# A change to a kernel

A Trainium2 kernel in Tile for eight cores. Each change is traced through the code before it is run; then its result is given, and at the end why.

## The inputs

From the reference program:

~~~python
D_MODEL = 1024
BATCH = 1
SEQ = 256
DEPTH = 2
N_A_LAYERS = DEPTH // 2
N_B_LAYERS = DEPTH - N_A_LAYERS
PLE_DIM = 256
NORM_EPS = 1e-6
GDN_HEADS = 8
GDN_HEAD_DIM = 128
GDN_KEY_DIM = GDN_HEADS * GDN_HEAD_DIM
GDN_VALUE_DIM = GDN_HEADS * GDN_HEAD_DIM
GDN_CONV = 4
GDN_CHUNK = 64
GDN_QKV_DIM = 2 * GDN_KEY_DIM + GDN_VALUE_DIM
GDN_IN_DIM = GDN_QKV_DIM + GDN_VALUE_DIM + 2 * GDN_HEADS
SB_Q_HEADS = 16
SB_KV_HEADS = 4
SB_GROUP = SB_Q_HEADS // SB_KV_HEADS
SB_HEAD_DIM = 64
SB_BLOCK = 128
MOE_GROUPS = 4
MOE_EXPERTS_PER_GROUP = 8
MOE_N_EXPERTS = MOE_GROUPS * MOE_EXPERTS_PER_GROUP
MOE_TOP_K = 2
MOE_D_EXPERT = 256
kernel_name = "yoco_gdn_stickbreak_hmoe"
~~~

The reference program's inputs, by name, type and shape, before any split over the cores:

~~~text
x: bfloat16 [1, 256, 1024]
p: bfloat16 [2, 1, 256, 256]
attn_norm: bfloat16 [2, 1024]
moe_norm: bfloat16 [2, 1024]
ple_norm: bfloat16 [2, 1024]
gdn_w_in: bfloat16 [1, 1024, 4112]
gdn_conv: bfloat16 [1, 4, 3072]
gdn_a_log: bfloat16 [1, 8]
gdn_dt_bias: bfloat16 [1, 8]
gdn_o_norm: bfloat16 [1, 128]
gdn_w_out: bfloat16 [1, 1024, 1024]
kv_norm: bfloat16 [1024]
w_kv: bfloat16 [1024, 512]
sb_w_q: bfloat16 [1, 1024, 1024]
sb_w_out: bfloat16 [1, 1024, 1024]
moe_w_group: bfloat16 [2, 1024, 4]
moe_b_group: bfloat16 [2, 4]
moe_w_expert: bfloat16 [2, 1024, 32]
moe_b_expert: bfloat16 [2, 32]
moe_w_gate: bfloat16 [2, 4, 8, 1024, 256]
moe_w_up: bfloat16 [2, 4, 8, 1024, 256]
moe_w_down: bfloat16 [2, 4, 8, 256, 1024]
ple_w_gate: bfloat16 [2, 1024, 1024]
ple_w_proj: bfloat16 [2, 256, 1024]
final_norm: bfloat16 [1024]
~~~

## The kernel

This version passes the check below. Parts that the changes do not touch are left out, as marked.

~~~python
import math
import concourse.bass as bass
from concourse import mybir
from concourse.masks import make_identity
BF = mybir.dt.bfloat16
HF = mybir.dt.float16
F32 = mybir.dt.float32
I32 = mybir.dt.int32
AF = mybir.ActivationFunctionType
OP = mybir.AluOpType
AX = mybir.AxisListType
ET = mybir.EngineType
ALL = ("core_a", "core_b", "hbm")
# ... lines 14 to 20 stand in the diff
    moe = (None, ("core_a", "core_b"), "hbm", None, None)
    col = (None, None, ALL)
    return {
        "moe_w_gate": moe,
        "moe_w_up": moe,
# ... lines 26 to 37 left out
def kernel(tc, ins, outs):
    nc = tc.nc
    V, S, G, T, SY = nc.vector, nc.scalar, nc.gpsimd, nc.tensor, nc.sync
    out = outs[0]
    with (
        tc.sbuf_pool(name="w", bufs=1) as W,
        tc.sbuf_pool(name="a", bufs=1) as A,
# ... lines 45 to 51 stand in the diff
            n = 512 if dt == F32 else 1024
            return PS.tile([128, n], dt, name="bank", tag="bank", bufs=6)
        def acc_bank():
            return PS.tile([128, 512], F32, name="acc", tag="acc", bufs=2)
        x_sb = D.tile([128, 2, 1024], BF, name="x_sb")
# ... lines 57 to 61 left out
        S.dma_start(out=sm1[:], in_=ins["attn_norm"][0].rearrange("(k p) -> k p", p=128))
        w_in = D.tile([128, 4, 8, 128], BF, name="w_in")
        w_ab16 = D.tile([128, 8, 16], BF, name="w_ab16")
        S.dma_start(out=w_ab16[:], in_=wiv[:, :, 4096:4112])
        sc2 = D.tile([128, 2], BF, name="sc2")
        S.dma_start(out=sc2[:, 0:1], in_=ins["gdn_a_log"][0:1, :].broadcast_to([128, 1]))
        S.dma_start(out=sc2[:, 1:2], in_=ins["gdn_dt_bias"][0:1, :].broadcast_to([128, 1]))
        S.preload_act_table_set("natural_log_exp_and_others")
# ... lines 70 to 89 left out
        wr = [W.tile([128, 8, 36], BF, name=f"wr{l}") for l in range(2)]
        b_r = A.tile([1, 2, 36], BF, name="b_r")
        fn_b = A.tile([128, 128], BF, name="fn_b")
# ... lines 93 to 101 left out
        w_pg = [W.tile([128, 8, 128], BF, name=f"w_pg{l}") for l in range(2)]
# ... lines 103 to 105 left out
        w_so = W.tile([128, 8, 128], BF, name="w_so")
        gate_t = A.tile([1, 16], F32, name="gate_t")
        ngate = [0]
        def gate(ap):
            i = ngate[0]
            ngate[0] += 1
            SY.dma_start(out=gate_t[0:1, i : i + 1], in_=ap)
        def load_gu(l, js, parts=(0, 1)):
# ... lines 114 to 139 left out
        idf = A.tile([128, 128], F32, name="idf")
# ... lines 141 to 147 left out
        idb = A.tile([128, 128], BF, name="idb")
        V.tensor_copy(out=idb[:], in_=idf[:])
        idh = A.tile([128, 128], HF, name="idh")
        V.tensor_copy(out=idh[:], in_=idf[:])
        mhalf = A.tile([128, 2], F32, name="mhalf")
        V.memset(mhalf[:], -0.5)
        half = A.tile([128, 2], F32, name="half")
        V.memset(half[:], 0.5)
        onest = A.tile([128, 1], F32, name="onest")
        V.memset(onest[:], 1.0)
        m3_up = A.tile([128, 384], HF, name="m3_up")
# ... lines 159 to 164 left out
        ones_b = A.tile([128, 128], BF, name="ones_b")
        V.memset(ones_b[:], 1.0)
        negones_h = A.tile([128, 128], HF, name="negones_h")
        V.memset(negones_h[:], -1.0)
        pid_v = V.partition_id()
        def select(dst, src, cmp, fill, cm, step, base=0):
# ... lines 171 to 209 left out
        V.tensor_scalar(out=m_lo2[:], in0=m_lo[:], scalar1=NEG, scalar2=None, op0=OP.add)
        def evac(i, out_, in_):
            if i % 2 == 0:
                S.copy(out=out_, in_=in_)
            else:
                V.tensor_copy(out=out_, in_=in_)
        def dummy(n, w=512):
            p = bank()
            for _ in range(n):
                T.matmul(p[:, 0:w], lhsT=warm[:, 0:128], rhs=warm[:, 0:w], start=True, stop=True)
        def row_bcast(dst_psum, col):
            for a in range(2):
                T.matmul(
                    dst_psum[:, a * 128 : a * 128 + 128],
                    lhsT=col[:, a : a + 1].broadcast_to([128, 128]),
                    rhs=idf[:],
                    is_transpose=True,
                    start=True,
                    stop=True,
                )
# ... lines 230 to 232 left out
        V.scalar_tensor_tensor(
# ... lines 234 to 239 left out
            accum_out=ss0[:, 0:1],
        )
        S.activation(out=junk[:, 1], in_=x_sb[:, 1, :], func=AF.Square, accum_out=ss0[:, 1:2])
        psx = [bank(BF) for _ in range(4)]
        where = {0: (0, 0), 1: (0, 1), 2: (1, 0), 3: (1, 1), 4: (2, 0), 5: (2, 1), 6: (3, 0), 7: (3, 1)}
        ps = bank(BF)
        T.transpose(ps[:, 0:8], sm1[:], idb[0:8, 0:8])
        g0 = D.tile([128, 8], F32, name="g0")
        V.tensor_copy(out=g0[:], in_=ps[:, 0:8])
        korder = (0, 1, 4, 2, 3, 5, 6, 7)
        for a in range(2):
            for k in (0, 1, 4, 5, 2, 3, 6, 7):
                b_, i_ = where[k]
                c = i_ * 256 + a * 128
                T.transpose(psx[b_][:, c : c + 128], x_sb[:, a, k * 128 : k * 128 + 128], idb[:])
        ms0 = D.tile([128, 2], F32, name="ms0")
        rstd0 = D.tile([128, 2], F32, name="rstd0")
        xT = D.tile([128, 8, 256], HF, name="xT")
        def x_out(k):
            b_, i_ = where[k]
            src = psx[b_][:, i_ * 256 : i_ * 256 + 256]
# ... lines 261 to 266 left out
        V.tensor_scalar(out=ms0[:], in0=ss0[:], scalar1=1.0 / 1024, scalar2=EPS, op0=OP.mult, op1=OP.add)
        G.tensor_tensor(out=rstd0[:], in0=ms0[:], in1=mhalf[:], op=OP.pow)
# ... lines 269 to 271 left out
        V.tensor_copy(out=scf[:], in_=sc2[:])
# ... lines 273 to 288 left out
        prr = bank()
# ... lines 290 to 299 left out
        ps = bank(BF)
# ... lines 301 to 304 left out
        S.activation(out=nea[:], in_=scf[:, 0:1], func=AF.Exp)
        S.copy(out=rrow0[:], in_=prr[:, 0:256])
# ... lines 307 to 309 left out
        V.tensor_tensor(out=u[:, 0, :].unsqueeze(2), in0=pabv[:, :, bass.ds(pid_v, 1)], in1=rc, op=OP.mult)
# ... lines 311 to 318 left out
        V.tensor_scalar(out=u[:, 0, :], in0=u[:, 0, :], scalar1=scf[:, 1:2], scalar2=None, op0=OP.add)
        V.tensor_scalar(out=u[:, 1, :], in0=u[:, 1, :], scalar1=80.0, scalar2=None, op0=OP.min)
        V.tensor_copy(out=gc[:], in_=ps[:, 0:12])
        au = D.tile([128, 2], F32, name="au")
        S.activation(out=au[:], in_=u[:, 0, :], func=AF.Abs)
        S.activation(out=au[:], in_=au[:], func=AF.Exp, scale=-1.0)
        lu = D.tile([128, 2], F32, name="lu")
        S.activation(out=lu[:], in_=au[:], func=AF.Ln, bias=onest[:], scale=1.0)
        S.preload_act_table_set("exp_and_others")
        bi = D.tile([128, 2], F32, name="bi")
        S.activation(out=bi[:], in_=u[:, 1, :], func=AF.Exp)
# ... lines 330 to 341 left out
        def silu_th(p, name):
            th = D.tile([128, 256], F32, name=name + "_th")
# ... lines 344 to 353 left out
        V.scalar_tensor_tensor(out=sp[:], in0=u[:, 0, :], scalar=0.0, in1=lu[:], op0=OP.max, op1=OP.add)
        gst = D.tile([128, 2], F32, name="gst")
        V.tensor_scalar(out=gst[:], in0=sp[:], scalar1=nea[:], scalar2=-1.0, op0=OP.mult, op1=OP.mult)
# ... lines 357 to 369 left out
        V.tensor_copy(out=cols[:, 0, :], in_=pg[:, 0:2])
        V.tensor_scalar(out=cols[:, 1, :], in0=pg[:, 0:2], scalar1=-1.0, scalar2=None, op0=OP.mult)
        S.activation(out=ksq[:], in_=k2[:], func=AF.Square)
        V.tensor_scalar(out=bi[:], in0=bi[:], scalar1=-1.0, scalar2=-1.0, op0=OP.mult, op1=OP.add)
        def rowmat(dst, cs, masks):
            if masks is not None:
                T.matmul(dst, lhsT=idh[:], rhs=masks, start=True, stop=False)
            for i, c in enumerate(cs):
                T.matmul(
# ... lines 379 to 381 left out
                    is_transpose=True,
# ... lines 383 to 407 left out
        V.tensor_scalar(out=kn[:], in0=psk[:, 0:2], scalar1=4 * EPS, scalar2=None, op0=OP.add)
        V.reciprocal(out=s2[:], in_=s2[:])
        kq = D.tile([128, 2], F32, name="kq")
        G.tensor_tensor(out=kq[:], in0=kn[:], in1=half[:], op=OP.pow)
# ... lines 412 to 428 left out
        nl_incl = A.tile([128, 128], HF, name="nl_incl")
# ... lines 430 to 445 left out
        S.activation(out=e_out[:, 0:128], in_=pe_o[:, 0:128], func=AF.Exp, bias=cols[:, 0, 0:1])
        S.activation(out=e_out[:, 128:384], in_=pe_o[:, 128:384], func=AF.Exp, bias=cols[:, 0, 1:2])
        rs = D.tile([128, 2], F32, name="rs")
        V.scalar_tensor_tensor(out=rs[:], in0=kq[:], scalar=-0.5, in1=s2[:], op0=OP.mult, op1=OP.mult)
# ... lines 450 to 493 left out
        for a in range(2):
            S.activation(
# ... lines 496 to 498 left out
                scale=rs[:, a : a + 1],
# ... lines 500 to 524 left out
        py = bank()
# ... lines 526 to 534 left out
        S.copy(out=Y1[:], in_=py[:, 0:384])
        def apply(py, e, y):
            for b in range(2):
                T.matmul(py[:, ysl[b]], lhsT=idh[:], rhs=y[:, ysl[b]], start=True, stop=False)
                T.matmul(py[:, ysl[b]], lhsT=e[b], rhs=y[:, ysl[b]], start=False, stop=True)
        pz_ = acc_bank()
        def z_half(a):
            for k in range(8):
                T.matmul(
                    pz_[:, a * 128 : a * 128 + 128],
                    lhsT=xT[:, k, a * 128 : a * 128 + 128],
                    rhs=w_in[:, 3, k, :],
                    start=k == 0,
                    stop=k == 7,
                )
        E2 = D.tile([128, 2, 2, 128], HF, name="E2")
        Y2 = D.tile([128, 384], HF, name="Y2")
        S.activation(out=ea[:, 0:256], in_=pe_a[:, 0:256], func=AF.Exp, bias=cols[:, 1, 0:1])
        S.activation(out=ea[:, 256:384], in_=pe_a[:, 256:384], func=AF.Exp, bias=cols[:, 1, 1:2])
        p1 = [bank() for _ in range(2)]
        py = bank()
# ... lines 556 to 558 left out
        for b in range(2):
            T.matmul(p1[b][:, 0:128], lhsT=E1[:, b, 1], rhs=E1[:, b, 0], start=True, stop=True)
            T.matmul(p1[b][:, 128:256], lhsT=E1[:, b, 0], rhs=E1[:, b, 1], start=True, stop=True)
            evac(b, E2[:, b].rearrange("p i c -> p (i c)"), p1[b][:, 0:256])
        q_th = silu_th(pq, "q2")
# ... lines 564 to 569 stand in the diff
        p1 = bank()
# ... lines 571 to 584 stand in the diff
        qsq = D.tile([128, 256], BF, name="qsq")
# ... lines 586 to 613 stand in the diff
        T.matmul(po[1][:, 0:128], lhsT=MT[:], rhs=X[:, 0:128], start=False, stop=True)
# ... lines 615 to 621 stand in the diff
                out=junk[:, 0, a * 128 : a * 128 + 128],
                in_=po[a][:, 0:128],
                func=AF.Square,
# ... lines 625 to 639 stand in the diff
        for a in range(2):
            sl = slice(a * 128, a * 128 + 128)
            V.scalar_tensor_tensor(
# ... lines 643 to 705 stand in the diff
        w_q2 = W.tile([128, 8, 128], HF, name="w_q2")
        w_k2 = W.tile([128, 8, 2, 64], HF, name="w_k2")
        w_v2 = W.tile([128, 8, 64], HF, name="w_v2")
        def prep():
            ps = bank(BF)
            T.transpose(ps[:, 0:21], sm2[:], idb[0:21, 0:21])
            ps2 = bank()
            T.matmul(
                ps2[:, 0:72], lhsT=ones_b[0:1, :], rhs=b_r[:].rearrange("p l n -> p (l n)"), start=True, stop=True
            )
            V.tensor_copy(out=smT[:], in_=ps[:, 0:21])
            V.tensor_scalar(
                out=w_go2[:].rearrange("p k n -> p (k n)"),
                in0=w_go[:].rearrange("p k n -> p (k n)"),
                scalar1=smT[:, 20:21],
# ... lines 721 to 724 left out
            dummy(6)
        def fold_q():
            V.tensor_tensor(
                out=w_q2[:], in0=w_q[:], in1=smT[:, 0:8].unsqueeze(2).broadcast_to([128, 8, 128]), op=OP.mult
# ... lines 729 to 744 left out
        def embed(l):
            ps = bank(BF)
            for kk in range(2):
                for a in range(2):
                    T.transpose(
                        ps[:, kk * 256 + a * 128 : kk * 256 + a * 128 + 128],
                        p_sb[:, l, a, kk * 128 : kk * 128 + 128],
                        idb[:],
                    )
            pT = L.tile([128, 2, 256], HF, name=f"pT{l}", tag="pT")
            V.tensor_copy(out=pT[:].rearrange("p k t -> p (k t)"), in_=ps[:, 0:512])
# ... lines 756 to 765 left out
            e = L.tile([128, 256], HF, name=f"emb{l}", tag="emb")
            S.activation(out=e[:], in_=pe[:, 0:256], func=AF.Copy, scale=0.5)
            return e
        def moe(acc, l):
            nm_ = f"m{l}"
# ... lines 771 to 778 stand in the diff
                    load_d(0)
                    SY.dma_start(out=w_q[:], in_=ins["sb_w_q"][0].rearrange("(k p) n -> p k n", p=128))
# ... lines 781 to 819 stand in the diff
            V.tensor_tensor(
                out=d[:], in0=lg[:, :, 0:4], in1=gm[:].unsqueeze(2).broadcast_to([128, 2, 4]), op=OP.subtract
            )
            em = tl([128, 2, 4, 8], F32, "em")
            for a in range(2):
                V.scalar_tensor_tensor(
                    out=em[:, a],
                    in0=d[:, a].unsqueeze(2).broadcast_to([128, 4, 8]),
                    scalar=1e30,
                    in1=lg[:, a, 4:36].rearrange("p (g e) -> p g e", e=8),
                    op0=OP.mult,
                    op1=OP.add,
                )
            emf = em[:].rearrange("p a g e -> p a (g e)")
            mx = tl([128, 2, 8], F32, "mx")
            for a in range(2):
                V.max(out=mx[:, a, :], in_=emf[:, a])
            sel = tl([128, 2, 32], HF, "sel")
            V.tensor_tensor(out=sel[:], in0=emf, in1=mx[:, :, 1:2].broadcast_to([128, 2, 32]), op=OP.is_ge)
            pp = bank()
            dummy(1)
# ... lines 841 to 843 left out
            pos = tl([128, 2, 4], F32, "pos")
# ... lines 845 to 877 left out
            for f in range(2):
                for k in range(8):
                    for j in range(4):
                        T.matmul(
# ... lines 882 to 886 left out
                            tile_position=(0, 32 * j),
# ... lines 888 to 918 left out
            th = tl([128, 2, 128], F32, "th")
# ... lines 920 to 939 left out
            PWA = tl([128, 8, 256], HF, "PWA")
            yg = tl([128, 8, 128], HF, "yg")
            py = [bank() for _ in range(4)]
            for f in range(2):
                for q in range(4):
                    for j in range(4):
                        T.matmul(
# ... lines 947 to 951 left out
                            tile_position=(0, 32 * j),
                        )
            for q in range(4):
                evac(q, yg[:, q * 2 : q * 2 + 2, :].rearrange("p k d -> p (k d)"), py[q][:, 0:256])
            YA = tl([128, 8, 128], HF, "YA")
            with tc.collective(replica_groups=GROUPS, shared_outs=[PWA[:], YA[:]], sems=2) as cc:
                rp, ry = cc.sems
                ip = cc.remote_dma_broadcast_einops(PWA[:], PWT[:], remote_sem=rp, repeat="R p f -> S p R f")
                iy = cc.remote_dma_broadcast_einops(YA[:], yg[:], remote_sem=ry, rearrange="R p S f -> S p R f")
                cc.wait_inc(rp, ip, acquire=[PWA[:]])
                cc.wait_inc(ry, iy, acquire=[YA[:]])
            gate(yg[0:1, 7, 126:128].bitcast(F32))
            load_ple(l)
            if l == 1:
                SY.dma_start(out=fn_b[:], in_=ins["final_norm"].rearrange("(o n) -> o n", o=1).broadcast_to([128, 128]))
            dummy(3)
            cv = nc.values_load(cnti[0:1, 0:1], min_val=0, max_val=256)
            with tc.If(cv > SLOTS):
                yp = tl([128, 2, 1024], F32, "yp")
                V.memset(yp[:], 0.0)
                fgu = tl([128, 512], F32, "fgu")
                ft = tl([128, 256], F32, "ft")
                fh = tl([128, 256], HF, "fh")
                fhT = tl([128, 2, 128], HF, "fhT")
                with tc.For_i(0, 4, 1) as j:
                    for a in range(2):
                        pf = bank()
# ... lines 979 to 990 stand in the diff
                        )
                        V.tensor_tensor(out=ft[:], in0=ft[:], in1=fgu[:, 256:512], op=OP.mult)
                        V.tensor_tensor(
                            out=fh[:], in0=ft[:], in1=wl[:, a, bass.ds(j, 1)].broadcast_to([128, 256]), op=OP.mult
                        )
                        pt_ = bank(HF)
                        for f in range(2):
                            T.transpose(pt_[:, f * 128 : f * 128 + 128], fh[:, f * 128 : f * 128 + 128], idh[:])
                        V.tensor_copy(out=fhT[:].rearrange("p f s -> p (f s)"), in_=pt_[:, 0:256])
                        for half in range(2):
                            sl = slice(half * 512, half * 512 + 512)
                            pf = bank()
                            for f in range(2):
                                T.matmul(
                                    pf[:],
                                    lhsT=fhT[:, f],
                                    rhs=w_d[l][:, bass.ds(j, 1), f, sl].rearrange("p o d -> p (o d)"),
# ... lines 1008 to 1010 left out
                            V.tensor_tensor(out=yp[:, a, sl], in0=yp[:, a, sl], in1=pf[:], op=OP.add)
                yh = tl([128, 8, 2, 128], HF, "yh")
                V.tensor_copy(out=yh[:], in_=yp[:].rearrange("p a (s d) -> p s a d", s=8))
                PWAf = PWA[:]
                alltoall(PWAf, yh[:].rearrange("p s a d -> p s (a d)"))
                V.memset(YA[:], 0.0)
                V.tensor_reduce(
                    out=yp[:, 0, 0:256], in_=PWA[:].rearrange("p r f -> p f r"), axis=AX.X, op=OP.add
                )
                V.tensor_copy(out=YA[:, 0:2, :].rearrange("p r d -> p (r d)"), in_=yp[:, 0, 0:256])
# ... lines 1021 to 1042 stand in the diff
            es = []
            def during():
                dummy(2)
                es.append(embed(l))
                dummy(3)
                if l == 0:
                    fold_q()
            def loads():
# ... lines 1051 to 1082 stand in the diff
            fold_v()
            dummy(6)
        def at_loads():
# ... lines 1086 to 1174 stand in the diff
            for i in range(2):
# ... lines 1176 to 1205 stand in the diff
        late_pool.__exit__(None, None, None)
~~~

## The check

Each version is built for the chip and then run in the instruction-level simulator with its race detector on. The run must end, and the outputs must be finite and agree with the reference within bounds. A version can fail by a data race, a semaphore race, a deadlock, NaN or inf, wrong values, a read of memory that it has not written, or a refusal by the build. The simulator fills memory that was never written with NaN and refuses most reads of bytes that still belong to an earlier tile. Tile gives a tile its slot at its first write; tiles of one tag take their slots in the order in which the code first writes them, while other ready work may be reordered; a deadlock over slots is found when the kernel is built.

## Change 1, to the kernel above

~~~diff
--- before.py
+++ after.py
@@ -14,7 +14,7 @@
 GROUPS = [list(range(8))]
 EPS = 1e-6
 NEG = -30000.0
-PAY = 260
+PAY = 130
 SHIFT = 8192.0
 SLOTS = 32
 def input_shard_spec():
@@ -45,7 +45,7 @@
         tc.psum_pool(name="ps", bufs=6) as PS,
         tc.manual_schedule(),
     ):
-        o_all = A.tile([128, 8, 256], HF, name="o_all")
+        o_all = [A.tile([128, 8, 128], HF, name=f"o_all{a}") for a in range(2)]
         gd_pool = tc.sbuf_pool(name="gd", bufs=1)
         D = gd_pool.__enter__()
         def bank(dt=F32):
@@ -564,6 +564,10 @@
         apply(py, [E1[:, b, 1] for b in range(2)], Y1)
         S.copy(out=Y2[:], in_=py[:, 0:384])
         z_half(0)
+        r0h = D.tile([128, 2], F32, name="r0h")
+        V.tensor_scalar(out=r0h[:], in0=rstd0[:], scalar1=0.5, scalar2=None, op0=OP.mult)
+        ms4 = D.tile([128, 2], F32, name="ms4")
+        V.tensor_scalar(out=ms4[:], in0=ms0[:], scalar1=4.0, scalar2=None, op0=OP.mult)
         q2 = silu_mul(q_th, pq, "q2", HF)
         E4 = D.tile([128, 2, 128], HF, name="E4")
         Y3 = D.tile([128, 384], HF, name="Y3")
@@ -571,14 +575,14 @@
         py = bank()
         for b in range(2):
             T.matmul(p1[:, b * 128 : b * 128 + 128], lhsT=E2[:, b, 0], rhs=E2[:, b, 1], start=True, stop=True)
+        z_half(1)
         V.tensor_copy(out=E4[:].rearrange("p b c -> p (b c)"), in_=p1[:, 0:256])
+        zth = D.tile([128, 256], F32, name="zth")
+        for a in range(2):
+            sl = slice(a * 128, a * 128 + 128)
+            S.activation(out=zth[:, sl], in_=pz_[:, sl], func=AF.Tanh, scale=r0h[:, a : a + 1])
         apply(py, [E2[:, b, 1] for b in range(2)], Y2)
         S.copy(out=Y3[:], in_=py[:, 0:384])
-        r0h = D.tile([128, 2], F32, name="r0h")
-        V.tensor_scalar(out=r0h[:], in0=rstd0[:], scalar1=0.5, scalar2=None, op0=OP.mult)
-        ms4 = D.tile([128, 2], F32, name="ms4")
-        V.tensor_scalar(out=ms4[:], in0=ms0[:], scalar1=4.0, scalar2=None, op0=OP.mult)
-        z_half(1)
         pgq = bank()
         T.matmul(pgq[:, 0:256], lhsT=k2[:, 0:128], rhs=q2[:], start=True, stop=True)
         T.matmul(pgq[:, 256:384], lhsT=k2[:, 128:256], rhs=q2[:, 128:256], start=True, stop=True)
@@ -586,28 +590,27 @@
         S.activation(out=qsq[:], in_=q2[:], func=AF.Square, scale=math.sqrt(128 * EPS))
         at = D.tile([128, 384], HF, name="at")
         V.tensor_tensor(out=at[:], in0=pgq[:, 0:384], in1=ea[:], op=OP.mult)
-        zth = D.tile([128, 256], F32, name="zth")
         zg = D.tile([128, 256], F32, name="zg")
-        for a in range(2):
-            sl = slice(a * 128, a * 128 + 128)
-            S.activation(out=zth[:, sl], in_=pz_[:, sl], func=AF.Tanh, scale=r0h[:, a : a + 1])
-        V.scalar_tensor_tensor(out=zg[:], in0=zth[:], scalar=1.0, in1=pz_[:, 0:256], op0=OP.add, op1=OP.mult)
+        S.preload_act_table_set("natural_log_exp_and_others")
         X = D.tile([128, 384], HF, name="X")
         py = bank()
         apply(py, [E4[:, b] for b in range(2)], Y3)
-        S.copy(out=X[:], in_=py[:, 0:384])
+        V.tensor_copy(out=X[:], in_=py[:, 0:384])
+        V.scalar_tensor_tensor(out=zg[:], in0=zth[:], scalar=1.0, in1=pz_[:, 0:256], op0=OP.add, op1=OP.mult)
         pqe = bank()
         for a in range(2):
             T.matmul(
                 pqe[:, a : a + 1], lhsT=qsq[:, a * 128 : a * 128 + 128], rhs=ones_b[:, 0:1], start=True, stop=True
             )
         qe = D.tile([128, 2], F32, name="qe")
-        V.tensor_scalar(out=qe[:], in0=pqe[:, 0:2], scalar1=512 * EPS * EPS, scalar2=None, op0=OP.add)
+        V.scalar_tensor_tensor(
+            out=qe[:], in0=pqe[:, 0:2], scalar=512 * EPS * EPS, in1=ms4[:], op0=OP.add, op1=OP.mult
+        )
         pm = bank()
         T.matmul(pm[:, 0:128], lhsT=idh[:], rhs=at[:, 128:256], start=True, stop=False)
         T.matmul(pm[:, 0:128], lhsT=X[:, 256:384], rhs=at[:, 256:384], start=False, stop=True)
         MT = D.tile([128, 128], HF, name="MT")
-        S.copy(out=MT[:], in_=pm[:, 0:128])
+        V.tensor_copy(out=MT[:], in_=pm[:, 0:128])
         po = [bank() for _ in range(2)]
         T.matmul(po[0][:, 0:128], lhsT=at[:, 0:128], rhs=X[:, 0:128], start=True, stop=True)
         T.matmul(po[1][:, 0:128], lhsT=at[:, 256:384], rhs=X[:, 128:256], start=True, stop=False)
@@ -615,7 +618,7 @@
         so = D.tile([128, 2], F32, name="so")
         ro = D.tile([128, 2], F32, name="ro")
         on = D.tile([128, 256], HF, name="on")
-        o_pay = A.tile([128, 256], HF, name="o_pay")
+        o_pay = [A.tile([128, 128], HF, name=f"o_pay{a}") for a in range(2)]
         pot = [bank(HF) for _ in range(2)]
         def out_sq(a):
             S.activation(
@@ -625,15 +628,10 @@
                 scale=math.sqrt(1.0 / 128),
                 accum_out=so[:, a : a + 1],
             )
-            V.scalar_tensor_tensor(
-                out=so[:, a : a + 1],
-                in0=so[:, a : a + 1],
-                scalar=qe[:, a : a + 1],
-                in1=ms4[:, a : a + 1],
-                op0=OP.add,
-                op1=OP.mult,
-            )
-            G.tensor_tensor(out=ro[:, a : a + 1], in0=so[:, a : a + 1], in1=mhalf[:, 0:1], op=OP.pow)
+            S.activation(
+                out=ro[:, a : a + 1], in_=so[:, a : a + 1], func=AF.Ln, scale=ms4[:, a : a + 1], bias=qe[:, a : a + 1]
+            )
+            S.activation(out=ro[:, a : a + 1], in_=ro[:, a : a + 1], func=AF.Exp, scale=-0.5)
         out_sq(0)
         out_sq(1)
         dummy(4)
@@ -643,63 +641,77 @@
                 out=on[:, sl], in0=po[a][:, 0:128], scalar=ro[:, a : a + 1], in1=zg[:, sl], op0=OP.mult, op1=OP.mult
             )
             T.transpose(pot[a][:, 0:128], on[:, sl], idh[:])
-            evac(a, o_pay[:, sl], pot[a][:, 0:128])
+            evac(a, o_pay[a][:], pot[a][:, 0:128])
         x_c = A.tile([128, 2, 128], BF, name="x_c")
         V.tensor_copy(out=x_c[:], in_=x_sb[:, :, bass.ds(pid_v * 128, 128)])
         gd_pool.__exit__(None, None, None)
         late_pool = tc.sbuf_pool(name="late", bufs=1)
         L = late_pool.__enter__()
-        def allgather(dst, src):
-            with tc.collective(replica_groups=GROUPS, shared_outs=[dst], sems=1) as cc:
-                (recv,) = cc.sems
-                inc = cc.remote_dma_broadcast_einops(dst, src, remote_sem=recv, repeat="R p f -> S p R f")
-                cc.wait_inc(recv, inc, acquire=[dst])
+        def allgather(dsts, srcs):
+            with tc.collective(replica_groups=GROUPS, shared_outs=[d[:] for d in dsts], sems=2) as cc:
+                incs = [
+                    cc.remote_dma_broadcast_einops(d[:], s_[:], remote_sem=m_, repeat="R p f -> S p R f")
+                    for d, s_, m_ in zip(dsts, srcs, cc.sems)
+                ]
+                for d, m_, i_ in zip(dsts, cc.sems, incs):
+                    cc.wait_inc(m_, i_, acquire=[d[:]])
         def alltoall(dst, src):
             with tc.collective(replica_groups=GROUPS, shared_outs=[dst], sems=1) as cc:
                 (recv,) = cc.sems
                 inc = cc.remote_dma_broadcast_einops(dst, src, remote_sem=recv, rearrange="R p S f -> S p R f")
                 cc.wait_inc(recv, inc, acquire=[dst])
-        def share_h(acc, gain, name, kfac, loads, during=None):
-            payf = L.tile([128, PAY // 2], F32, name=name + "pay", tag="sh_pay", bufs=2)
-            pay = payf[:].bitcast(HF)
+        def accs_bank():
+            return [acc_bank() for _ in range(2)]
+        def share_h(accs, gain, name, kfac, loads, during=None):
+            payf = [L.tile([128, PAY // 2], F32, name=f"{name}pay{a}", tag=f"sh_pay{a}", bufs=2) for a in range(2)]
             sq = L.tile([128, 256], BF, name=name + "sq", tag="sh_sq", bufs=2)
-            S.activation(out=sq[:], in_=acc[:, 0:256], func=AF.Square)
             p = bank()
             for a in range(2):
-                T.matmul(
-                    p[:, a : a + 1], lhsT=sq[:, a * 128 : a * 128 + 128], rhs=ones_b[:, 0:1], start=True, stop=True
-                )
-            if gain is None:
-                S.copy(out=pay[:, 0:256], in_=acc[:, 0:256])
-            else:
-                S.activation(out=pay[:, 0:256], in_=acc[:, 0:256], func=AF.Copy, scale=gain)
-            V.tensor_scalar(
-                out=payf[:, 128:130],
-                in0=p[:, 0:2],
-                scalar1=kfac / 1024,
-                scalar2=kfac * EPS / 8,
-                op0=OP.mult,
-                op1=OP.add,
-            )
-            hTf = L.tile([128, 8, PAY // 2], F32, name=name + "hT", tag="hT", bufs=2)
-            allgather(hTf[:], payf[:])
-            gate(payf[0:1, 0:1])
+                sl = slice(a * 128, a * 128 + 128)
+                h = accs[a][:, 0:128]
+                pay = payf[a][:].bitcast(HF)
+                S.activation(out=sq[:, sl], in_=h, func=AF.Square)
+                T.matmul(p[:, a : a + 1], lhsT=sq[:, sl], rhs=ones_b[:, 0:1], start=True, stop=True)
+                if gain is None:
+                    V.tensor_copy(out=pay[:, 0:128], in_=h)
+                else:
+                    V.tensor_scalar(out=pay[:, 0:128], in0=h, scalar1=gain, scalar2=None, op0=OP.mult)
+                V.tensor_scalar(
+                    out=payf[a][:, 64:65],
+                    in0=p[:, a : a + 1],
+                    scalar1=kfac / 1024,
+                    scalar2=kfac * EPS / 8,
+                    op0=OP.mult,
+                    op1=OP.add,
+                )
+            hTf = [L.tile([128, 8, PAY // 2], F32, name=f"{name}hT{a}", tag=f"hT{a}", bufs=2) for a in range(2)]
+            allgather(hTf, payf)
+            gate(payf[1][0:1, 0:1])
             loads()
             hl = L.tile([128, 2, 256], HF, name=name + "hl", tag="hl", bufs=2)
-            V.tensor_copy(out=hl[:, 0], in_=acc[:, 0:256])
-            V.tensor_tensor(out=hl[:, 1], in0=acc[:, 0:256], in1=hl[:, 0], op=OP.subtract)
+            for a in range(2):
+                sl = slice(a * 128, a * 128 + 128)
+                S.copy(out=hl[:, 0, sl], in_=accs[a][:, 0:128])
+                V.tensor_tensor(out=hl[:, 1, sl], in0=accs[a][:, 0:128], in1=hl[:, 0, sl], op=OP.subtract)
             if during is not None:
                 during()
-            ss = L.tile([128, 2], F32, name=name + "ss", tag="sh_ss", bufs=2)
-            V.tensor_reduce(
-                out=ss[:], in_=hTf[:, :, 128:130].rearrange("p r t -> p t r"), axis=AX.X, op=OP.add
-            )
-            r = L.tile([128, 2], F32, name=name + "r", tag="sh_r", bufs=2)
-            G.tensor_tensor(out=r[:], in0=ss[:], in1=mhalf[:], op=OP.pow)
-            return hTf, hTf[:].bitcast(HF), hl, r
-        def residual(acc, hl):
-            for i in range(2):
-                T.matmul(acc[:, 0:256], lhsT=idh[:], rhs=hl[:, i], start=i == 0, stop=False)
+            r = []
+            for a in range(2):
+                ss = L.tile([128, 1], F32, name=f"{name}ss{a}", tag=f"sh_ss{a}", bufs=2)
+                V.tensor_reduce(out=ss[:], in_=hTf[a][:, :, 64:65].rearrange("p r t -> p t r"), axis=AX.X, op=OP.add)
+                r.append(L.tile([128, 1], F32, name=f"{name}r{a}", tag=f"sh_r{a}", bufs=2))
+                G.tensor_tensor(out=r[a][:], in0=ss[:], in1=mhalf[:, 0:1], op=OP.pow)
+            return [t[:].bitcast(HF) for t in hTf], hl, r
+        def residual(accs, hl):
+            for a in range(2):
+                for i in range(2):
+                    T.matmul(
+                        accs[a][:, 0:128],
+                        lhsT=idh[:],
+                        rhs=hl[:, i, a * 128 : a * 128 + 128],
+                        start=i == 0,
+                        stop=False,
+                    )
         smT = A.tile([128, 21], F32, name="smT")
         w_go2 = W.tile([128, 8, 128], HF, name="w_go2")
         b_row = A.tile([128, 2, 36], F32, name="b_row")
@@ -771,8 +783,7 @@
             def tl(shape, dt, n, bufs=1):
                 return L.tile(shape, dt, name=nm_ + n, tag="mp_" + n, bufs=bufs)
             def during():
-                if l == 1:
-                    S.preload_act_table_set("exp_and_others")
+                S.preload_act_table_set("exp_and_others")
                 dummy(7)
             def loads():
                 if l == 0:
@@ -781,39 +792,28 @@
                 else:
                     load_gu(1, (3,))
                     load_d(1)
-            hTf, hT, hl, rstd = share_h(acc, smT[:, 16 + l : 17 + l], nm_, 1.0, loads, during)
-            pr = bank()
+            hT, hl, rstd = share_h(acc, smT[:, 16 + l : 17 + l], nm_, 1.0, loads, during)
+            pr = [bank() for _ in range(2)]
+            h_tok = tl([128, 2, 8, 128], HF, "tok")
+            lg = tl([128, 2, 36], F32, "lg")
             for a in range(2):
                 for k in range(8):
-                    T.matmul(
-                        pr[:, a * 64 : a * 64 + 36],
-                        lhsT=hT[:, k, a * 128 : a * 128 + 128],
-                        rhs=wr[l][:, k, :],
-                        start=k == 0,
-                        stop=k == 7,
-                    )
-            h_tok = tl([128, 2, 8, 128], HF, "tok")
-            for a in range(2):
+                    T.matmul(pr[a][:, 0:36], lhsT=hT[a][:, k, 0:128], rhs=wr[l][:, k, :], start=k == 0, stop=k == 7)
                 ps = bank(HF)
                 for k in range(8):
-                    T.transpose(ps[:, k * 128 : k * 128 + 128], hT[:, k, a * 128 : a * 128 + 128], idh[:])
-                S.activation(
-                    out=h_tok[:, a].rearrange("p k d -> p (k d)"),
-                    in_=ps[:, 0:1024],
-                    func=AF.Copy,
-                    scale=rstd[:, a : a + 1],
-                )
-            dummy(3)
-            lg = tl([128, 2, 36], F32, "lg")
-            for a in range(2):
+                    T.transpose(ps[:, k * 128 : k * 128 + 128], hT[a][:, k, 0:128], idh[:])
                 V.scalar_tensor_tensor(
                     out=lg[:, a, :],
-                    in0=pr[:, a * 64 : a * 64 + 36],
-                    scalar=rstd[:, a : a + 1],
+                    in0=pr[a][:, 0:36],
+                    scalar=rstd[a][:],
                     in1=b_row[:, l, :],
                     op0=OP.mult,
                     op1=OP.add,
                 )
+                S.activation(
+                    out=h_tok[:, a].rearrange("p k d -> p (k d)"), in_=ps[:, 0:1024], func=AF.Copy, scale=rstd[a][:]
+                )
+            dummy(3)
             gm = tl([128, 2], F32, "gm")
             V.tensor_reduce(out=gm[:], in_=lg[:, :, 0:4], axis=AX.X, op=OP.max)
             d = tl([128, 2, 4], F32, "d")
@@ -979,12 +979,12 @@
                         for k in range(8):
                             T.matmul(
                                 pf[:],
-                                lhsT=hT[:, k, a * 128 : a * 128 + 128],
+                                lhsT=hT[a][:, k, 0:128],
                                 rhs=w_gu[l][:, bass.ds(j, 1), k].rearrange("p o i f -> p (o i f)"),
                                 start=k == 0,
                                 stop=k == 7,
                             )
-                        V.tensor_scalar(out=fgu[:], in0=pf[:], scalar1=rstd[:, a : a + 1], scalar2=None, op0=OP.mult)
+                        V.tensor_scalar(out=fgu[:], in0=pf[:], scalar1=rstd[a][:], scalar2=None, op0=OP.mult)
                         S.activation(out=ft[:], in_=fgu[:, 0:256], func=AF.Tanh, scale=0.5)
                         V.scalar_tensor_tensor(
                             out=ft[:], in0=ft[:], scalar=1.0, in1=fgu[:, 0:256], op0=OP.add, op1=OP.mult
@@ -1021,22 +1021,30 @@
                 V.memset(PWA[:], 0.0)
                 V.tensor_copy(out=PWA[:, 0, 0:128], in_=idh[:])
                 V.tensor_copy(out=PWA[:, 1, 128:256], in_=idh[:])
-            acc2 = acc_bank()
+            acc2 = accs_bank()
             residual(acc2, hl)
             dummy(2)
-            for r in range(8):
-                T.matmul(acc2[:, 0:256], lhsT=YA[:, r, :], rhs=PWA[:, r, :], start=False, stop=r == 7)
+            for a in range(2):
+                for r in range(8):
+                    T.matmul(
+                        acc2[a][:, 0:128],
+                        lhsT=YA[:, r, :],
+                        rhs=PWA[:, r, a * 128 : a * 128 + 128],
+                        start=False,
+                        stop=r == 7,
+                    )
             return acc2
-        allgather(o_all[:], o_pay[:])
-        gate(o_pay[0:1, 0:2].bitcast(F32))
+        allgather(o_all, o_pay)
+        gate(o_pay[1][0:1, 0:2].bitcast(F32))
         load_gu(0, (3,), (1,))
         load_p(0)
         prep()
-        acc = acc_bank()
-        for a in range(2):
-            T.matmul(acc[:, a * 128 : a * 128 + 128], lhsT=x_c[:, a, :], rhs=idb[:], start=a == 0, stop=False)
-        for k in range(8):
-            T.matmul(acc[:, 0:256], lhsT=w_go2[:, k, :], rhs=o_all[:, k, :], start=False, stop=k == 7)
+        acc = accs_bank()
+        for a in range(2):
+            T.matmul(acc[a][:, 0:128], lhsT=x_c[:, a, :], rhs=idb[:], start=True, stop=False)
+        for a in range(2):
+            for k in range(8):
+                T.matmul(acc[a][:, 0:128], lhsT=w_go2[:, k, :], rhs=o_all[a][:, k, :], start=False, stop=k == 7)
         acc = moe(acc, 0)
         def ple_gate(acc, l):
             nm_ = f"p{l}"
@@ -1051,32 +1059,29 @@
                 if l == 0:
                     load_kv()
                     load_router(1)
-            hTf, hT, hl, rh = share_h(acc, smT[:, 18 + l : 19 + l], nm_, 4.0, loads, during)
+            hT, hl, rh = share_h(acc, smT[:, 18 + l : 19 + l], nm_, 4.0, loads, during)
             e = es[0]
-            pg_ = bank()
-            for a in range(2):
+            th = L.tile([128, 256], HF, name=nm_ + "th", tag="pth")
+            m = L.tile([128, 256], HF, name=nm_ + "m", tag="pm")
+            pg_ = [bank() for _ in range(2)]
+            def half(a):
+                sl = slice(a * 128, a * 128 + 128)
                 for k in range(8):
                     T.matmul(
-                        pg_[:, a * 128 : a * 128 + 128],
-                        lhsT=hT[:, k, a * 128 : a * 128 + 128],
-                        rhs=w_pg[l][:, k, :],
-                        start=k == 0,
-                        stop=k == 7,
+                        pg_[a][:, 0:128], lhsT=hT[a][:, k, 0:128], rhs=w_pg[l][:, k, :], start=k == 0, stop=k == 7
                     )
-            th = L.tile([128, 256], HF, name=nm_ + "th", tag="pth")
-            m = L.tile([128, 256], HF, name=nm_ + "m", tag="pm")
-            for a in range(2):
-                sl = slice(a * 128, a * 128 + 128)
-                S.activation(out=th[:, sl], in_=pg_[:, sl], func=AF.Tanh, scale=rh[:, a : a + 1])
+                S.activation(out=th[:, sl], in_=pg_[a][:, 0:128], func=AF.Tanh, scale=rh[a][:])
                 V.tensor_tensor(out=m[:, sl], in0=th[:, sl], in1=e[:, sl], op=OP.mult)
-            return m, hl, e
-        m, hl, e = ple_gate(acc, 0)
-        acc = acc_bank()
+            return m, hl, e, half
+        m, hl, e, half = ple_gate(acc, 0)
+        acc = accs_bank()
         residual(acc, hl)
-        for src in (e, m):
-            for a in range(2):
-                sl = slice(a * 128, a * 128 + 128)
-                T.matmul(acc[:, sl], lhsT=src[:, sl], rhs=idh[:], start=False, stop=(src is m and a == 1))
+        for a in range(2):
+            T.matmul(acc[a][:, 0:128], lhsT=e[:, a * 128 : a * 128 + 128], rhs=idh[:], start=False, stop=False)
+        half(0)
+        half(1)
+        for a in range(2):
+            T.matmul(acc[a][:, 0:128], lhsT=m[:, a * 128 : a * 128 + 128], rhs=idh[:], start=False, stop=True)
         def at_during():
             S.preload_act_table_set("natural_log_exp_and_others")
             fold_k()
@@ -1086,89 +1091,117 @@
             SY.dma_start(out=w_so[:], in_=ins["sb_w_out"][0].rearrange("(k p) n -> p k n", p=128))
             load_gu(1, (0, 1))
             load_gu(1, (2,), (0,))
-        hTf, hT, hl, rstd = share_h(acc, None, "at", 1.0, at_loads, at_during)
+        hT, hl, rstd = share_h(acc, None, "at", 1.0, at_loads, at_during)
         pk_ = bank()
-        for k in range(8):
-            T.matmul(
-                pk_[:, 0:256],
-                lhsT=w_k2[:, k].rearrange("p i d -> p (i d)"),
-                rhs=hT[:, k, 0:256],
-                start=k == 0,
-                stop=k == 7,
-            )
         pq_ = bank()
-        for k in range(8):
-            T.matmul(
-                pq_[:, 0:256], lhsT=w_q2[:, k, :], rhs=hT[:, k, 0:256], start=k == 0, stop=k == 7
-            )
         prr = bank()
-        row_bcast(prr, rstd)
+        pv_ = bank()
         rr = L.tile([128, 256], F32, name="rr")
-        S.copy(out=rr[:], in_=prr[:, 0:256])
         kT = L.tile([128, 256], HF, name="kT")
-        V.tensor_tensor(out=kT[:], in0=pk_[:, 0:256], in1=rr[:], op=OP.mult)
         qT = L.tile([128, 256], HF, name="qT")
-        V.scalar_tensor_tensor(out=qT[:], in0=pq_[:, 0:256], scalar=0.125, in1=rr[:], op0=OP.mult, op1=OP.mult)
-        pv_ = bank()
-        for a in range(2):
+        vt = L.tile([128, 2, 64], HF, name="vt")
+        for a in range(2):
+            sl = slice(a * 128, a * 128 + 128)
             for k in range(8):
                 T.matmul(
-                    pv_[:, a * 64 : a * 64 + 64],
-                    lhsT=hT[:, k, a * 128 : a * 128 + 128],
-                    rhs=w_v2[:, k, :],
+                    pk_[:, sl],
+                    lhsT=w_k2[:, k].rearrange("p i d -> p (i d)"),
+                    rhs=hT[a][:, k, 0:128],
                     start=k == 0,
                     stop=k == 7,
                 )
-        vt = L.tile([128, 2, 64], HF, name="vt")
-        for a in range(2):
-            S.activation(out=vt[:, a, :], in_=pv_[:, a * 64 : a * 64 + 64], func=AF.Copy, scale=rstd[:, a : a + 1])
-        pz = [bank() for _ in range(2)]
-        pr_ = [bank() for _ in range(2)]
+            for k in range(8):
+                T.matmul(pq_[:, sl], lhsT=w_q2[:, k, :], rhs=hT[a][:, k, 0:128], start=k == 0, stop=k == 7)
+            T.matmul(
+                prr[:, sl], lhsT=rstd[a][:].broadcast_to([128, 128]), rhs=idf[:], is_transpose=True, start=True, stop=True
+            )
+            S.copy(out=rr[:, sl], in_=prr[:, sl])
+            V.tensor_tensor(out=kT[:, sl], in0=pk_[:, sl], in1=rr[:, sl], op=OP.mult)
+            V.scalar_tensor_tensor(
+                out=qT[:, sl], in0=pq_[:, sl], scalar=0.125, in1=rr[:, sl], op0=OP.mult, op1=OP.mult
+            )
+        for a in range(2):
+            for k in range(8):
+                T.matmul(
+                    pv_[:, a * 64 : a * 64 + 64], lhsT=hT[a][:, k, 0:128], rhs=w_v2[:, k, :], start=k == 0, stop=k == 7
+                )
+        for a in range(2):
+            S.activation(out=vt[:, a, :], in_=pv_[:, a * 64 : a * 64 + 64], func=AF.Copy, scale=rstd[a][:])
+        m3v = m3_up[:].rearrange("p (i c) -> p i c", c=128)
+        pz = [bank() for _ in range(3)]
+        pr_ = [bank() for _ in range(3)]
+        hp = [slice(64 * i, 64 * i + 64) for i in range(2)]
         for dst, last in ((pz, True), (pr_, False)):
-            for hd_ in range(2):
-                ph = slice(64 * hd_, 64 * hd_ + 64)
-                d_ = dst[hd_]
-                T.matmul(d_[:, 0:384], lhsT=idh[:], rhs=m3_up[:], start=True, stop=False)
-                T.matmul(d_[:, 0:256], lhsT=kT[ph, 0:128], rhs=qT[ph, :], start=False, stop=False)
-                T.matmul(d_[:, 256:384], lhsT=kT[ph, 128:256], rhs=qT[ph, 128:256], start=False, stop=last)
-        po_ = acc_bank()
-        zc = [L.tile([128, 384], F32, name=f"zc{i}") for i in range(2)]
-        spz = [L.tile([128, 384], HF, name=f"spz{i}") for i in range(2)]
-        atn = [L.tile([128, 384], HF, name=f"atn{i}") for i in range(2)]
-        dummy(2)
-        for i in range(2):
-            V.tensor_scalar(out=zc[i][:], in0=pz[i][:, 0:384], scalar1=60.0, scalar2=None, op0=OP.min)
-        for i in range(2):
+            for u_ in range(3):
+                d_ = dst[u_]
+                T.matmul(
+                    d_[:, 0:256],
+                    lhsT=idh[:],
+                    rhs=m3v[:, 0:3:2, :] if u_ == 0 else m3_up[:, 128:384],
+                    start=True,
+                    stop=False,
+                )
+                for i in range(2):
+                    ph = hp[i] if u_ == 0 else hp[u_ - 1]
+                    ks_ = 0 if u_ == 0 else i
+                    qs_ = 0 if u_ == 0 else 1
+                    T.matmul(
+                        d_[:, i * 128 : i * 128 + 128],
+                        lhsT=kT[ph, ks_ * 128 : ks_ * 128 + 128],
+                        rhs=qT[ph, qs_ * 128 : qs_ * 128 + 128],
+                        start=False,
+                        stop=last and i == 1,
+                    )
+        po_ = accs_bank()
+        zc = [L.tile([128, 256], F32, name=f"zc{i}") for i in range(3)]
+        spz = [L.tile([128, 256], HF, name=f"spz{i}") for i in range(3)]
+        atn = [L.tile([128, 256], HF, name=f"atn{i}") for i in range(3)]
+        o2_pay = [L.tile([128, 128], HF, name=f"o2_pay{a}") for a in range(2)]
+        o2_all = [L.tile([128, 8, 128], HF, name=f"o2_all{a}") for a in range(2)]
+        for i in range(3):
+            V.tensor_scalar(out=zc[i][:], in0=pz[i][:, 0:256], scalar1=60.0, scalar2=None, op0=OP.min)
+        for i in range(3):
             S.activation(out=zc[i][:], in_=zc[i][:], func=AF.Exp)
             S.activation(out=zc[i][:], in_=zc[i][:], func=AF.Ln, bias=onest[:], scale=1.0)
+        for i in range(3):
+            V.tensor_tensor(out=spz[i][:], in0=pz[i][:, 0:256], in1=zc[i][:], op=OP.max)
+            T.matmul(pr_[i][:, 0:256], lhsT=nl_incl[:], rhs=spz[i][:], start=False, stop=i == 0)
+            if i:
+                T.matmul(pr_[i][:, 0:128], lhsT=negones_h[:], rhs=spz[i][:, 128:256], start=False, stop=True)
+            S.activation(out=atn[i][:], in_=pr_[i][:, 0:256], func=AF.Exp)
         for i in range(2):
-            V.tensor_tensor(out=spz[i][:], in0=pz[i][:, 0:384], in1=zc[i][:], op=OP.max)
-            T.matmul(pr_[i][:, 0:256], lhsT=nl_incl[:], rhs=spz[i][:, 0:256], start=False, stop=False)
-            T.matmul(pr_[i][:, 128:256], lhsT=negones_h[:], rhs=spz[i][:, 256:384], start=False, stop=False)
-            T.matmul(pr_[i][:, 256:384], lhsT=nl_incl[:], rhs=spz[i][:, 256:384], start=False, stop=True)
-            S.activation(out=atn[i][:], in_=pr_[i][:, 0:384], func=AF.Exp)
+            T.matmul(
+                po_[0][hp[i], 0:128],
+                lhsT=vt[:, 0, :],
+                rhs=atn[0][:, i * 128 : i * 128 + 128],
+                start=True,
+                stop=True,
+                tile_position=(0, 64 * i),
+            )
+        V.tensor_copy(out=o2_pay[0][:], in_=po_[0][:, 0:128])
         for i in range(2):
-            oh = po_[64 * i : 64 * i + 64, :]
-            T.matmul(
-                oh[:, 0:256], lhsT=vt[:, 0, :], rhs=atn[i][:, 0:256], start=True, stop=False, tile_position=(0, 64 * i)
-            )
-            T.matmul(
-                oh[:, 128:256], lhsT=vt[:, 1, :], rhs=atn[i][:, 256:384], start=False, stop=True, tile_position=(0, 64 * i)
-            )
-        o2_pay = L.tile([128, 256], HF, name="o2_pay")
-        V.tensor_copy(out=o2_pay[:], in_=po_[:, 0:256])
-        o2_all = L.tile([128, 8, 256], HF, name="o2_all")
-        allgather(o2_all[:], o2_pay[:])
-        gate(o2_pay[0:1, 0:2].bitcast(F32))
+            for ks_ in range(2):
+                T.matmul(
+                    po_[1][hp[i], 0:128],
+                    lhsT=vt[:, ks_, :],
+                    rhs=atn[1 + i][:, ks_ * 128 : ks_ * 128 + 128],
+                    start=ks_ == 0,
+                    stop=ks_ == 1,
+                    tile_position=(0, 64 * i),
+                )
+        V.tensor_copy(out=o2_pay[1][:], in_=po_[1][:, 0:128])
+        allgather(o2_all, o2_pay)
+        gate(o2_pay[1][0:1, 0:2].bitcast(F32))
         load_gu(1, (2,), (1,))
         load_p(1)
-        acc = acc_bank()
+        acc = accs_bank()
         residual(acc, hl)
         dummy(6)
-        for k in range(8):
-            T.matmul(acc[:, 0:256], lhsT=w_so[:, k, :], rhs=o2_all[:, k, :], start=False, stop=k == 7)
+        for a in range(2):
+            for k in range(8):
+                T.matmul(acc[a][:, 0:128], lhsT=w_so[:, k, :], rhs=o2_all[a][:, k, :], start=False, stop=k == 7)
         acc = moe(acc, 1)
-        m, hl, e = ple_gate(acc, 1)
+        m, hl, e, half = ple_gate(acc, 1)
         pt = bank()
         for a in range(2):
             sl = slice(a * 128, a * 128 + 128)
@@ -1176,30 +1209,48 @@
                 T.matmul(pt[:, sl], lhsT=hl[:, i, sl], rhs=idh[:], start=i == 0, stop=i == 1)
         uu = L.tile([128, 256], F32, name="uu")
         V.tensor_tensor(out=uu[:], in0=pt[:, 0:256], in1=e[:], op=OP.add)
+        half(0)
+        half(1)
+        S.preload_act_table_set("natural_log_exp_and_others")
         h6 = L.tile([128, 256], F32, name="h6")
-        f_payf = L.tile([128, PAY // 2], F32, name="f_pay")
-        f_pay = f_payf[:].bitcast(HF)
+        f_payf = [L.tile([128, PAY // 2], F32, name=f"f_pay{a}") for a in range(2)]
         sqf = L.tile([128, 256], BF, name="sqf")
         ssp = L.tile([128, 2], F32, name="ssp")
         for a in range(2):
             sl = slice(a * 128, a * 128 + 128)
             V.tensor_tensor(out=h6[:, sl], in0=m[:, sl], in1=uu[:, sl], op=OP.add)
-            S.activation(out=sqf[:, sl], in_=h6[:, sl], func=AF.Square, accum_out=ssp[:, a : a + 1])
-            V.tensor_tensor(out=f_pay[:, sl], in0=h6[:, sl], in1=fn_b[:], op=OP.mult)
-        V.tensor_scalar(
-            out=f_payf[:, 128:130], in0=ssp[:], scalar1=1.0 / 1024, scalar2=EPS / 8, op0=OP.mult, op1=OP.add
-        )
-        f_allf = L.tile([128, 8, PAY // 2], F32, name="f_all", tag="hT", bufs=2)
-        allgather(f_allf[:], f_payf[:])
-        f_all = f_allf[:].bitcast(HF)
-        ssf = L.tile([128, 2], F32, name="ssf")
-        V.tensor_reduce(out=ssf[:], in_=f_allf[:, :, 128:130].rearrange("p r t -> p t r"), axis=AX.X, op=OP.add)
+            V.scalar_tensor_tensor(
+                out=sqf[:, sl],
+                in0=h6[:, sl],
+                scalar=1.0,
+                in1=h6[:, sl],
+                op0=OP.mult,
+                op1=OP.mult,
+                accum_out=ssp[:, a : a + 1],
+            )
+            G.tensor_tensor(
+                out=f_payf[a][:].bitcast(HF)[:, 0:128], in0=h6[:, sl], in1=fn_b[:], op=OP.mult
+            )
+            V.tensor_scalar(
+                out=f_payf[a][:, 64:65],
+                in0=ssp[:, a : a + 1],
+                scalar1=1.0 / 1024,
+                scalar2=EPS / 8,
+                op0=OP.mult,
+                op1=OP.add,
+            )
+        f_allf = [L.tile([128, 8, PAY // 2], F32, name=f"f_all{a}", tag=f"hT{a}", bufs=2) for a in range(2)]
+        allgather(f_allf, f_payf)
         rf = L.tile([128, 2], F32, name="rf")
-        G.tensor_tensor(out=rf[:], in0=ssf[:], in1=mhalf[:], op=OP.pow)
-        for a in range(2):
+        for a in range(2):
+            r_ = rf[:, a : a + 1]
+            V.tensor_reduce(out=r_, in_=f_allf[a][:, :, 64:65].rearrange("p r t -> p t r"), axis=AX.X, op=OP.add)
+            S.activation(out=r_, in_=r_, func=AF.Ln)
+            S.activation(out=r_, in_=r_, func=AF.Exp, scale=-0.5)
             fo = L.tile([128, 8, 128], BF, name=f"fo{a}")
-            src = f_all[:, :, a * 128 : a * 128 + 128]
-            V.tensor_scalar(out=fo[:], in0=src, scalar1=rf[:, a : a + 1], scalar2=None, op0=OP.mult)
+            V.tensor_scalar(
+                out=fo[:], in0=f_allf[a][:].bitcast(HF)[:, :, 0:128], scalar1=r_, scalar2=None, op0=OP.mult
+            )
             (SY if a == 0 else S).dma_start(
                 out=out[0, a * 128 : a * 128 + 128, :], in_=fo[:].rearrange("p r d -> p (r d)")
             )
~~~

### Trace

**1. The hunks in order.**
- `PAY` 260 → 130. `o_all` becomes two [128,8,128] tiles.
- GDN tail: `r0h`, `ms4`, `z_half(1)` and `zth` move earlier. `X` and `MT` are evacuated on VectorE, `qe` gains a factor `ms4`, and `ro` uses Ln/Exp on ScalarE.
- `o_pay` is split. `allgather` takes lists with `sems=2`.
- `share_h` and `residual` work per token half on two accumulators (tag `acc`, 2 slots). New tags are `sh_pay{a}`, `hT{a}`, `sh_ss{a}` and `sh_r{a}`.
- `moe`: `pr` becomes two banks. The `If` body indexes `hT[a]` and `rstd[a]`. `acc2` is a pair.
- `ple_gate` returns a closure `half`.
- Attention: k/q projections run per half. `pz` and `pr_` become three banks of 256 columns, regrouped by unit. `po_` is a pair, and `o2_pay`/`o2_all` are split.
- Final norm: per-half payload, GpSimd multiply, Ln/Exp.

**2. Payload layout.** Does every byte sent get written? `payf[a]` is [128,65] F32, 260 bytes. `pay[:, 0:128]` in HF covers bytes 0–255, and `payf[a][:, 64:65]` covers 256–259. The receiver has [128,8,65], bitcast to [128,8,130]. It reads `hT[a][:, k, 0:128]` and `hTf[a][:, :, 64:65]`. In the final norm, GpSimd writes bytes 0–255 of `f_payf[a]` and VectorE the last word. Nothing is left unwritten.

**3. GDN numbers.** Old: `(so + qe) * ms4`, then power -0.5. New: `qe = (pqe + 512*EPS*EPS) * ms4`, then Ln of `ms4*so + qe`, then Exp with scale -0.5. The two agree algebraically. The argument is positive because `ms4` is 4·(mean square + EPS). `ms4` and `r0h` are written before `qe` and `zth`. `zth` reads `pz_` after both `z_half` calls, and `zg` still follows `zth`. `qe` has one PSUM input (`pqe`), and so does `zg` (`pz_`). The Ln/Exp set is preloaded after the Tanh calls. The values hold.

**4. `allgather` with two semaphores.** Could one wait be met by the other transfer? Each `remote_dma_broadcast_einops` gets its own `m_` from `cc.sems`, and `cc.wait_inc(m_, i_, acquire=[d[:]])` pairs it with its own increment and destination. The PWA/YA collective has this same pairing with `rp` and `ry`. The semaphores stay separate.

**5. Accumulator slots.** `accs_bank()` takes both `acc` slots. In `moe(acc, 0)`, `acc[0]` and `acc[1]` are last read by `V.tensor_tensor(out=hl[:, 1, sl], ...)` in `share_h`. `acc2` is first written by `residual(acc2, hl)`, after those reads in code order. `ple_gate` has the same order: `hl`, then `residual`, then `half(0)`. `po_` first needs slots after the `at` share has finished, and `residual(acc, hl)` comes after `V.tensor_copy(out=o2_pay[1][:], ...)`. No writer waits on a later reader, so no cycle arises here.

**6. Bank slots in attention.** Six slots. `pk_`, `pq_`, `prr` and `pv_` take four; `pz[0]` and `pz[1]` take the other two. `pz[2]` and `pr_[0..2]` need the four released by `kT`, `qT`, `rr` and `vt`, all of which stand earlier and depend on nothing in `pz`. Total 3 + 3 = 6, with no `dummy` until `pz` and `pr_` have been read. No cycle.

**7. The name `half`.** It is first a [128,2] tile, read by `in1=half[:]` in the GDN part. The rebinding `m, hl, e, half = ple_gate(acc, 0)` runs afterwards, and `moe` has its own loop variable of that name. No printed later line expects the tile.

**8. Accumulation flags.** `residual` starts each `accs[a]` with `start=i == 0` in its own bank. The products follow with `start=False` and stop at r or k = 7. In `pk_`, half 1's `start=True` clears the bank's bits, but half 0's sums are finished and only bits are cleared, not data. Correct.

**9. Attention scores, contents.** Unit 0 takes mask blocks 0 and 2 (`m3v[:, 0:3:2, :]`), with head i in columns i·128, key block 0 and query block 0. Units 1 and 2 take head u−1, key blocks 0 and 1, query block 1, and mask blocks 1 and 2. The suffix term `negones_h` applies to units 1 and 2 only, with `if i:`. The mathematics is consistent. The strided rhs [128,2,128] against a 256-column output has equal element counts; whether the builder also compares ranks is not shown.

**10. Attention scores, placement in the array.** By hand for u_ = 0, dst = `pz`:
- `T.matmul(d_[:, 0:256], lhsT=idh[:], ...)` uses rows 0–127.
- i = 0: `ph = hp[0]`, so `kT[0:64, 0:128]` and `qT[0:64, 0:128]`, output `d_[:, 0:128]`.
- i = 1: `ph = hp[1]`, so `kT[64:128, 0:128]` and `qT[64:128, 0:128]`, output `d_[:, 128:256]`.

K is 64, so the operands' start partitions put i = 0 at row tile 0 and i = 1 at row tile 64. Both outputs cover all four quadrants of one bank, 128 fp32 columns each. They are adjacent on TensorE with no instruction between.

Does queue order protect the bank? The Trainium skill's TensorE page says matmuls on distinct row groups run concurrently, starting a few nanoseconds apart, although they finish in program order. Its PSUM page says different row tiles may not access one bank at once, that software must keep them apart, and that such writes into one bank × quadrant raise a collision, with error 1004 at four or more columns. Disjoint columns do not help, since the rule goes by bank. Tile gives two TensorE instructions on one tile queue order only, with no semaphore, so nothing separates the pair.

The removed code had `d_ = dst[hd_]`: head 0 (rows 0–63) wrote only `pz[0]`, and head 1 only `pz[1]`. The regrouping by query block removed that separation. The same pair recurs for dst = `pr_` at u_ = 0.

**11. Units 1 and 2, and `po_`.** Unit 1 uses `hp[0]` for both i, and unit 2 uses `hp[1]`: one row tile per bank. In `po_` the operands have all 128 rows, and the outputs start at `hp[i]`, which makes them column tiles on partitions 0–63 and 64–127, as `tile_position=(0, 64 * i)` states. Different column tiles may share a bank on disjoint partitions. Only unit 0 is exposed.

**12. Tail.** `rf` is reduced before Ln, and its sum includes EPS. The GpSimd multiply reads `h6` and `fn_b` in SBUF only. The `sqf` accumulation goes to F32 `ssp`. These are legal by the printed rules.

**13. Weighing.** The finding is step 10: two unsynchronised matmuls from row tiles 0 and 64 into the single bank of `pz[0]`, and again `pr_[0]`. It lies on the main path of every run. The strided rhs in step 9 is a smaller doubt about the build. The forecast is a PSUM bank conflict, reported as a data race, provided the race detector models row tiles.

Verdict before the run: it fails with a data race (chance of passing: 27 in 100).

### Result

The version failed with a data race.

~~~text
concourse.bass_interp.WorkerRaceCondition: Worker process crashed during simulation: 1 (exit code 1), 2 (exit code 1), 3 (exit code 1), 4 (exit code 1), 5 (exit code 1), 6 (exit code 1), 7 (exit code 1), 8 (exit code 1)
Worker 1 raised bass_rust.PsumBankConflict: PSUM bank conflict (core 0): PE WRITE(bank_1341) and the earlier PE WRITE(bank_1341) both use PSUM bank 3, partitions 0-31, and nothing orders them: the earlier instruction is PE instruction #972 and engine PE is only synchronized with PE instructions through #903. PSUM collision: two Tensor Engine matmuls from different row tiles (stationary operands at SBUF partitions 0 and 64, tiling mode 64x128) write the same PSUM bank quadrant (partitions 0-127 and 0-127) without ordering. The PE array runs different row tiles of one tiling mode concurrently; o [cut]
Prior Instruction I-1348 :  PE Matmult out=[dt.float32@bank_1341_set:[[512, 128], [1, 128]]] in=[dt.float16@qT_1281_set:[[256, 64], [1, 128]], dt.float16@kT_1280_set:[[256, 64], [1, 128]]] start_tensor_calc=False stop_tensor_calc=False tile_size=(64, 128) tile_position=(0, 0) ldweights=False  layer=timed_kernel
Current Instruction I-1349 :  PE Matmult out=[dt.float32@bank_1341_set+128:[[512, 128], [1, 128]]] in=[dt.float16@qT_1281_set+16384:[[256, 64], [1, 128]], dt.float16@kT_1280_set+16384:[[256, 64], [1, 128]]] start_tensor_calc=False stop_tensor_calc=True tile_size=(64, 128) tile_position=(64, 0) ldweights=False  update:S[PE_88]+=3 layer=timed_kernel
Prior Instruction Traceback:
File "kernel.py", line 1148, in kernel
T.matmul(
Current Instruction Traceback:
File "kernel.py", line 1148, in kernel_ker
~~~

## Trying a fix

Step 10 found it: #972 (I-1348, row tile 0) and I-1349 (row tile 64) are unit 0's heads in `bank_1341`, PSUM bank 3; `stop_tensor_calc=True` marks `pz[0]`. `pr_[0]` repeats it. A block-diagonal query with all 128 rows removes both row tiles and keeps three banks.

~~~diff
--- before.py
+++ after.py
@@ -1132,4 +1132,8 @@
         pr_ = [bank() for _ in range(3)]
         hp = [slice(64 * i, 64 * i + 64) for i in range(2)]
+        qz = L.tile([128, 256], HF, name="qz")
+        V.memset(qz[:], 0.0)
+        for i in range(2):
+            V.tensor_copy(out=qz[hp[i], i * 128 : i * 128 + 128], in_=qT[hp[i], 0:128])
         for dst, last in ((pz, True), (pr_, False)):
             for u_ in range(3):
@@ -1142,12 +1146,13 @@
                     stop=False,
                 )
+                if u_ == 0:
+                    T.matmul(d_[:, 0:256], lhsT=kT[:, 0:128], rhs=qz[:], start=False, stop=last)
+                    continue
+                ph = hp[u_ - 1]
                 for i in range(2):
-                    ph = hp[i] if u_ == 0 else hp[u_ - 1]
-                    ks_ = 0 if u_ == 0 else i
-                    qs_ = 0 if u_ == 0 else 1
                     T.matmul(
                         d_[:, i * 128 : i * 128 + 128],
-                        lhsT=kT[ph, ks_ * 128 : ks_ * 128 + 128],
-                        rhs=qT[ph, qs_ * 128 : qs_ * 128 + 128],
+                        lhsT=kT[ph, i * 128 : i * 128 + 128],
+                        rhs=qT[ph, 128:256],
                         start=False,
                         stop=last and i == 1,
~~~

Unit 0 now issues one full-row score product per bank. The zeros in `qz` cancel the other head, so columns 0–127 hold head 0 and 128–255 head 1, as before. Units 1 and 2 still keep one row tile per bank. The new risks are 512 bytes per partition in `late`, whose total is not shown, and a later fault that the crash hid, for instance in the split collectives or the final norm. Passing is more likely than not. Chance of passing: 80 in 100.

The patched version passed the check.

The pass confirms that unit 0's row-tile pair was the fault; the patched version was not run on a chip. The patch cures it: `pz[0]` and `pr_[0]` each receive one score product over all 128 rows, beside the mask product with `lhsT=idh[:]`, which already had all 128 rows, so no two row tiles write there. In each of those two banks it replaces two row-tiled products by one, and it adds `qz`, a memset and two copies. The three-unit grouping stays, and no other printed place needs mending.

## Why change 1 failed

The rule is in the Trainium skill's PSUM page: different row tiles of one tiling mode may not write one bank × quadrant without ordering, and disjoint columns do not help. Before the change, `d_ = dst[hd_]` gave each head its own bank. A chip is harmed: that page measured error 1004 at four or more fp32 columns, and each product here has 128.

The trace in hindsight. Step 10 decided it, and its account of the removed `d_ = dst[hd_]` is as the diff shows. One step is false. Step 8 says of the accumulators that "The products follow with `start=False` and stop at r or k = 7"; after `ple_gate(acc, 0)` the `residual` is followed by the `e` and `m` products, and the group stops at `m`. Step 9's "The mathematics is consistent" rests on `m3_up` and `nl_incl`, whose contents are set in lines that are left out; the patched version keeps the same masks and units, and its outputs agreed with the reference within bounds. Step 9's doubt about the strided rhs at build is settled, since the failing version's simulation already got past the build. Step 13's proviso about the detector is settled too: it models row tiles.

To carry over. When a change regroups matmuls with fewer than 128 contraction rows, list for each PSUM bank the SBUF start partitions of the operands written into it; products of one tiling mode from different row tiles that write one bank × quadrant with only queue order between them collide even with disjoint columns, adjacent or not in the code, if they can be in flight together. Give them separate banks, put a real wait between them, or make them one product over all 128 rows.
